# A change to a kernel

A Trainium2 kernel in raw Bass. Each change is traced through the code before it is run; then its result is given, and at the end why.

## The inputs

From the reference program:

~~~python
D_MODEL = 1024
BATCH = 1
SEQ = 256
DEPTH = 2
GRID_W = 64
CTX_LEN = 256
HEAD_DIM = 64
AXIS_DIM = HEAD_DIM // 2
ROPE_THETA = 10000.0
EPS = 1e-6
Q_BLOCK = 128
N_MOD = 6
GLA_HEADS = 4
GLA_DK = 64
GLA_DV = 128
GLA_GATE_RANK = 16
GLA_GATE_NORM = 16.0
GLA_CHUNK = 64
ATT_HEADS = 8
ATT_KV_HEADS = 2
SWA_HEADS = 16
SWA_KV_HEADS = 2
SWA_WINDOW = 128
MOE_GROUPS = 4
MOE_EXPERTS_PER_GROUP = 4
MOE_TOPK = 2
D_EXPERT = 256
EVEN_WIDTHS = (GLA_HEADS * GLA_DK, GLA_HEADS * GLA_DK, GLA_HEADS * GLA_DV, GLA_HEADS * GLA_DV,
               2 * GLA_GATE_RANK, ATT_HEADS * HEAD_DIM, ATT_KV_HEADS * HEAD_DIM, ATT_KV_HEADS * HEAD_DIM)
EVEN_IN = sum(EVEN_WIDTHS)
EVEN_MIX = GLA_HEADS * GLA_DV + ATT_HEADS * HEAD_DIM
ODD_Q = SWA_HEADS * HEAD_DIM
ODD_KV = SWA_KV_HEADS * HEAD_DIM
ODD_IN = ODD_Q + 2 * ODD_KV
ODD_MIX = ODD_Q
N_EVEN = (DEPTH + 1) // 2
N_ODD = DEPTH // 2
DEPTH_2 = 4
N_MIXERS = 4
RMS_EPS = 1e-6
NEG_INF = -1e30
TINY = 1e-30
A_HEADS = D_MODEL // HEAD_DIM
def setup_inputs(seed=0):
    out = dict(first_inputs(seed))
    for name, value in second_inputs(seed + 1).items():
        if name != "x":
            out[name + "_2"] = value
    return out
def setup_inputs(seed=0):
    import zlib
    import numpy as np
    out = dict(_drawn_inputs(seed))
    spreads = {}
    factors = {'norm_mix': 2.797,
     'gla_gate_b': 2.914,
     'gla_out_norm': 5.802,
     'att_q_norm': 8.0,
     'att_k_norm': 8.0,
     'swa_sink': 8.0,
     'swa_q_norm': 8.0,
     'swa_k_norm': 8.0,
     'router_group_b': 55.698,
     'router_expert_b': 18.489,
     'a_cmp_pos_k_2': 14.43,
     'b_sub_gain_2': 29.808,
     'norm_ffn': 3.551,
     'norm_post_2': 4.157}
    for name, (base, spread) in spreads.items():
        noise = np.random.default_rng([zlib.crc32(name.encode()), seed]).standard_normal(out[name].shape)
        drawn = base * np.exp(spread * noise) if base else spread * noise
        out[name] = jnp.asarray(drawn.astype(out[name].dtype))
    for name, factor in factors.items():
        out[name] = (out[name] * factor).astype(out[name].dtype)
    return out
~~~

## The kernel

This version passes the check below. Parts that the changes do not touch are left out, as marked.

~~~python
from contextlib import ExitStack
import numpy as np
import concourse.bass as bass
from concourse import mybir
F32 = mybir.dt.float32
F32R = mybir.dt.float32r
U32 = mybir.dt.uint32
ACT = mybir.ActivationFunctionType
ALU = mybir.AluOpType
AX = mybir.AxisListType
P = 128
S = 256
D = 1024
KT = D // P
LAT, CTX = 0, 1
NT = 2 * S // P
LT = S // P
HALF = 4 * 512
SLOTS = 3
# ... lines 20 to 22 left out
HD = 64
# ... lines 24 to 32 left out
NE, NG, EPG = 16, 4, 4
FE = 256
CMP_N, CMP_L, CMP_ST = (S - 32) // 16 + 1, 32, 16
LAMBDA_INIT = 0.8 - 0.6 * float(np.exp(-0.3))
IN_BLOCKS = {2: 7, 3: 8, 4: 7, 5: 8}
# ... lines 38 to 40 left out
def fields(table):
    at, out = 0, {}
# ... lines 43 to 46 left out
SMALL, N_SMALL = fields([
# ... lines 48 to 52 left out
CONST, N_CONST = fields([("ident", P), ("causal", LT * S), ("rope", LT * 64), ("diag2", P),
                         ("gla_masks", 2 * 7 * P)])
LATE, N_LATE = fields([("band", LT * 512), ("cmp_bias", LT * 16 * CMP_N), ("cmp_valid", LT * CMP_N)])
PHASE = max(2 * 7 * P, N_LATE)
DILATED, N_DILATED = fields([("dilated", 3 * LT * S), ("strict", LT * S)])
STREAM, N_CHUNKS = fields(
# ... lines 59 to 61 left out
def const_arrays():
# ... lines 63 to 68 left out
    row, col = (np.arange(S) // 64).astype(np.float32), (np.arange(S) % 64).astype(np.float32)
# ... lines 70 to 78 left out
    end = CMP_ST * np.arange(CMP_N) + CMP_L - 1
# ... lines 80 to 114 left out
def host_layout(a):
# ... lines 116 to 150 left out
    parts = {
# ... lines 152 to 162 left out
    for name, (lo, hi) in SMALL.items():
# ... lines 164 to 170 left out
class Banks:
    def __init__(self, banks, full, free):
        self.banks, self.full, self.free = banks, full, free
        self.fills = self.drains = 0
    def take(self, pe):
        n = self.fills
        if n >= len(self.banks):
            pe.wait_ge(self.free, n - len(self.banks) + 1)
        self.fills += 1
        return self.banks[n % len(self.banks)]
    def drained(self, pe, fills=None):
        fills = self.fills if fills is None else fills
        if fills:
            pe.wait_ge(self.free, fills)
    def filled_bank(self, eng):
        self.drains += 1
        eng.wait_ge(self.full, self.drains)
        return self.banks[(self.drains - 1) % len(self.banks)]
class Seen:
    def __init__(self, eng):
        self.eng, self.count = eng, {}
    def next(self, semaphore, n=1):
        self.count[semaphore.name] = self.count.get(semaphore.name, 0) + n
        self.eng.wait_ge(semaphore, self.count[semaphore.name])
def build_program(nc, d_x, d_ctx, d_w, d_small, d_post, d_const, d_late, d_dilated, d_out, layers=6):
    with ExitStack() as stack:
        def sb(name, *shape):
            return stack.enter_context(nc.sbuf_tensor(name, [P, *shape], F32))
        def sem(name):
            return stack.enter_context(nc.semaphore(name))
# ... lines 201 to 218 stand in the diff
        modA = sb("modA", 2, 2, KT, 2)
        cond = sb("cond", KT, 2)
        half_neg = sb("half_neg", 64)
# ... lines 222 to 228 stand in the diff
        def sm(name, pattern=None, **sizes):
            lo, hi = SMALL[name]
            v = small[:, lo:hi]
            return v.rearrange(pattern, **sizes) if pattern else v
        def cn(name):
            lo, hi = CONST[name]
            return const[:, lo:hi]
# ... lines 236 to 239 left out
        def late(name):
            lo, hi = LATE[name]
            return phase[:, lo:hi]
        band = late("band").rearrange("p (t k) -> p t k", t=LT)
        cmp_bias = late("cmp_bias").rearrange("p (t n) -> p t n", t=LT)
        cmp_valid = late("cmp_valid").rearrange("p (t n) -> p t n", t=LT)
        dilated = rows[:, 0:3 * LT * S].rearrange("p (g t k) -> p g t k", g=3, t=LT)
        strict = rows[:, 3 * LT * S:4 * LT * S].rearrange("p (t k) -> p t k", t=LT)
        gate_rows = rows[:, :].rearrange("p (s n) -> p s n", s=2)
        x_loaded, small_loaded, const_loaded = sem("x_loaded"), sem("small_loaded"), sem("const_loaded")
        late_loaded, dilated_loaded, post_loaded = sem("late_loaded"), sem("dilated_loaded"), sem("post_loaded")
# ... lines 251 to 257 stand in the diff
        chunk_used = sem("chunk_used")
        a_full, a_free = sem("a_full"), sem("a_free")
        s_full, s_free = sem("s_full"), sem("s_free")
        v_full, v_free = sem("v_full"), sem("v_free")
        masks_loaded = sem("masks_loaded")
# ... lines 263 to 290 left out
        d_full, d_free = sem("d_full"), sem("d_free")
        dve_step = sem("dve_step")
        pool_step = sem("pool_step")
        out_done = sem("out_done")
        A = Banks(bank[0:4], a_full, a_free)
# ... lines 296 to 301 stand in the diff
              1: Z[:, 0:NT * 1280].rearrange("p (t n) -> p t n", t=NT),
              2: Z[:, 0:LT * 3632].rearrange("p (t n) -> p t n", t=LT),
              3: Z[:, 0:LT * 4096].rearrange("p (t n) -> p t n", t=LT),
              4: Z[:, 0:LT * 3584].rearrange("p (t n) -> p t n", t=LT),
              5: Z[:, 0:LT * 4096].rearrange("p (t n) -> p t n", t=LT)}
        zo = {T: Z[:, 0:T * D].rearrange("p (t n) -> p t n", t=T) for T in (2, 4)}
        def ar(lo, n):
            return arena[:, lo:lo + n]
        mod_bank, mod_turn_bank = bank[4], bank[5]
        mod_rows_early = scratch[0:2, 0:512].rearrange("p (j n) -> p j n", j=4)
        mod_rows_late = mix[0:2, 0:NT, 768:896]
# ... lines 313 to 360 left out
        def _(act):
            seen = Seen(act)
            def drain(*copies, func=ACT.Copy):
                b = A.filled_bank(act)
                for dst, src, scale, bias in copies:
                    f = func if bias is None else ACT.Identity
                    i = nc.scalar.activation(dst, src(b), f, scale=scale, bias=0.0 if bias is None else bias)
                i.then_inc(a_free, 1)
            mod_copies = [0]
            def mod_copy(rows, n=1):
                for _ in range(min(n, MOD_STEPS - mod_copies[0])):
                    mod_copies[0] += 1
                    act.wait_ge(mod_full, mod_copies[0])
                    nc.scalar.activation(rows, mod_bank[0:2, :].rearrange("p (j n) -> p j n", j=4), ACT.Copy).then_inc(mod_copied, 1)
# ... lines 375 to 377 left out
            def chunk_high(n, full=None):
                slot = n % SLOTS
                act.wait_ge(slot_full[slot], 16 * (n // SLOTS + 1) if full is None else full)
                for h in range(2):
                    half = slice(h * HALF // 2, (h + 1) * HALF // 2)
                    nc.scalar.activation(ring_high[:, slot, half], ring[:, slot, half], ACT.Copy).then_inc(high_ready, 1)
            def chunks_high(first, n):
                for c in range(n):
                    chunk_high(first + c)
            def sum_squares(src, T, wait):
                for t in range(T):
                    wait(t)
                    nc.scalar.activation(scratch[:, :], src[:, t, :], ACT.Square, accum_out=ss[:, t:t + 1]).then_inc(sumsq_ready, 1)
# ... lines 391 to 428 stand in the diff
                    drain((dst[:, j * per * T * P:(j + 1) * per * T * P], lambda b: b[:, :], scale, None))
            def gate_row_copies(T):
                for s in range(T // LT):
                    for h in range(2):
                        drain((gate_rows[:, s, h * 512:(h + 1) * 512], lambda b: b[:, :], 1.0, None))
                whole["gates", T] = A.drains
            def exp_probs(u, src, dst, n, wait=True):
                return nc.scalar.activation(dst, src, ACT.Exp, bias=nmax[:, n:n + 1], accum_out=sums[:, n:n + 1])
            def pT_out(u, width):
                drain((pT_ring[u % 3][:, 0:width], lambda b, w=width: b[:, 0:w], 1.0, None))
            def experts(i):
                T = NT if i == 0 else LT
                N = T * P
                base = NE * i
                def silu(e, parity, first):
                    for f in range(2):
# ... lines 445 to 447 left out
                        nc.scalar.activation(silu_g[parity][:, f, 0:N], bank[f][:, 0:N], ACT.Silu).then_inc(g_free, 1)
                first = STREAM[f"experts{i}"][0]
# ... lines 450 to 465 left out
                per = 6 // SLOTS * 16
# ... lines 467 to 470 left out
            def route_exps(i):
                for _ in range(2):
                    seen.next(route_in)
                    src = route_buf[0] if _ == 0 else route_buf[1]
                    T = NT if i == 0 else LT
                    nc.scalar.activation(src[:, 0:4 * T], src[:, 0:4 * T], ACT.Exp).then_inc(route_out, 1)
            def modulate(i, which, T, split=None):
                features(T, lambda k, s: (modA[:, i, which, k, s:s + 1], modT[:, 48 * i + 24 * which + k, s:s + 1]), split)
            def wait_x(t):
                seen.next(x_ready)
            def first_layer(i):
                T = NT if i == 0 else LT
                sum_squares(x, NT, (lambda t: act.wait_ge(x_loaded, 32)) if i == 0 else wait_x)
# ... lines 484 to 506 stand in the diff
                if i == 0:
                    seen.next(mod_ready)
                modulate(i, 1, T, "experts")
                route_exps(i)
                experts(i)
                gate_row_copies(T)
                whole["gates2", i] = A.drains
            def gla():
                for dst, scale in ((qT, QSCALE), (kT, 1.0)):
                    for f in range(2):
                        drain((dst[:, f, :], lambda b: b[:, :], scale, None))
                drain((lrT[0:32, :], lambda b: b[0:32, :], 1.0, None))
# ... lines 519 to 522 left out
                nc.scalar.activation(X[1], X[1], ACT.Ln, bias=1.0).then_inc(gate_soft, 1)
                for n in range(len(LEVELS) + 1):
                    seen.next(expo_in)
                    nc.scalar.activation(X[n % 2], X[n % 2], ACT.Exp, scale=1.0 / GLA_GATE_NORM).then_inc(expo_out, 1)
                    if n >= 2:
                        mod_copy(mod_rows_late, MOD_LEVEL)
                for d in range(2):
                    drain((kst[:, d].rearrange("p f j k -> p (f j k)"), lambda b: b[:, :], 1.0, None))
                for d in range(2):
                    drain(*[(state[64 * o:64 * o + 64, d].rearrange("p f (o v) -> p f o v", o=2)[:, :, o, :],
                             lambda b, o=o: b[64 * o:64 * o + 64, :].rearrange("p (f o v) -> p f o v", f=2, o=2)[:, :, o, :], 1.0, None)
                            for o in range(2)])
                act.wait_ge(a_free, whole["z", 0])
# ... lines 536 to 538 left out
            def attention_heads(i):
                if i == 0:
                    q_features(aq, 4, NT, QSCALE)
                    for v in range(2):
                        drain((ak[:, v * 512:(v + 1) * 512], lambda b: b[:, :], 1.0, None))
# ... lines 544 to 553 left out
                else:
                    q_features(aq, 8, LT, QSCALE)
                    for v in range(2):
                        drain((ak[:, v * 512:(v + 1) * 512], lambda b: b[:, :], 1.0, None))
                    n_u = LT * 16
                    for u in range(n_u + 3):
                        if u >= 3:
                            pT_out(u - 3, 512)
                        if u < n_u:
                            seen.next(max_ready)
                            exp_probs(u, s_ring[u % 3][:, 0:512], p_ring[u % 3][:, 0:512], u)
                            nc.scalar.activation(esink[:, u:u + 1], sm("sink")[:, u % 16:u % 16 + 1], ACT.Exp,
                                                 bias=nmax[:, u:u + 1]).then_inc(probs_ready, 1)
            def second_layer(i):
# ... lines 568 to 574 stand in the diff
                {2: sparse, 3: differential, 4: dilated_heads, 5: stick}[i]()
                lo, hi = {2: (2560, 3584), 3: (3072, 4096), 4: (2560, 3584), 5: (3072, 4096)}[i]
                for t in range(LT):
                    n = nc.scalar.activation(zs[i][:, t, lo:hi], zs[i][:, t, lo:hi], ACT.Silu)
# ... lines 579 to 585 stand in the diff
            def sparse():
                q_features(aq, 8, LT, QSCALE)
                q_features(ak, 8, LT, 1.0)
                for src in range(2):
                    for j in range(2):
                        dst = pairs[src]
                        drain(*[(dst[lo:lo + 64, 2 * j:2 * j + 2, :],
                                 lambda b, lo=lo, o=o: b[lo:lo + 64, :].rearrange("p (h m o) -> p h m o", h=2, o=2)[:, :, :, o],
                                 1.0, None) for o, lo in ((0, 0), (1, 64))])
                whole["pairs"] = A.drains
                act.wait_ge(a_free, whole["z", 2])
                nc.scalar.activation(gates.rearrange("p (t n) -> p t n", t=LT), zs[2][:, :, 3584:3632], ACT.Exp,
                                     scale=-1.0).then_inc(cmp_out, 1)
                seen.next(cmp_in)
                nc.scalar.activation(gelu_t[0:60, :], gelu_t[0:60, :], ACT.Exp, scale=-1.0).then_inc(cmp_out, 1)
                for src in range(2):
                    for kt in range(2):
# ... lines 603 to 605 left out
                        else:
                            for hk in range(4):
                                dst = hidT_v[:, kt, hk, :, 0:CMP_N]
                                n = nc.scalar.activation(dst, b[:, hk * CMP_N:(hk + 1) * CMP_N].unsqueeze(1).broadcast_to([P, 4, CMP_N]), ACT.Copy)
                        n.then_inc(a_free, 1)
                drain((kcmpT[:, :], lambda b: b[:, 0:60], 1.0, None))
# ... lines 612 to 616 left out
                n.then_inc(a_free, 1)
                for qt in range(LT):
                    seen.next(cmp_in)
                    nc.scalar.activation(cmp_s[:, :], cmp_s[:, :], ACT.Exp).then_inc(cmp_out, 1)
                    drain((cmpT[:, :], lambda b: b[:, :], 1.0, None))
# ... lines 622 to 655 left out
            def stick():
# ... lines 657 to 660 left out
                for u in range(n_u + 3):
                    if u >= 3:
                        pT_out(u - 3, P * ((u - 3) // 16 + 1))
                    if u < n_u:
# ... lines 665 to 669 left out
                        nc.scalar.activation(mag, mag, ACT.Ln, bias=1.0).then_inc(soft_out, 1)
# ... lines 671 to 681 left out
        @block.tensor
        def _(pe):
            seen = Seen(pe)
            def chunk():
                n = len(tenancy)
                pe.wait_ge(slot_full[n % SLOTS], 16 * (n // SLOTS + 1))
# ... lines 688 to 699 stand in the diff
                return nc.tensor.matmul(out, left[1], right[0], start=False, stop=stop)
            half_count = [0]
            def chunk_done(ins):
                half_count[0] += 1
                ins.then_inc(chunk_used, 1)
                tenancy[-1][1:] = [chunk_used, half_count[0]]
            def chunk_done_with(pool):
                tenancy[-1][1:] = [pool.full, pool.fills]
# ... lines 708 to 732 left out
            def mod_late(n):
                for _ in range(min(n, MOD_STEPS - mod_steps[0])):
                    mod_step(mod_rows_late)
            def transposes(src, T):
                per = 4 // T
                for j in range(KT // per):
                    b = A.take(pe)
                    for n in range(per):
                        for t in range(T):
# ... lines 742 to 782 stand in the diff
            def project_small(T, w, N):
                hT = hT4 if T == 4 else hT2
                b = A.take(pe)
                for t in range(T):
                    for k in range(KT):
                        i = nc.tensor.matmul(b[:, t * N:(t + 1) * N], hT[:, k, t * P:(t + 1) * P], w[:, k, :],
                                             start=(k == 0), stop=(k == KT - 1))
                i.then_inc(a_full, 1)
            def gate_row_products(i, T, which):
                for s in range(T // LT):
                    for h in range(2):
# ... lines 794 to 798 left out
                        m.then_inc(a_full, 1)
            def head_features(src, n_ft, T):
                per = 4 // T
                for j in range(n_ft // per):
# ... lines 803 to 806 left out
                    i.then_inc(a_full, 1)
            def attend(n_u, score, turn, weigh, lag_events, lead=2):
                pT_at = {}
                for step in range(n_u + lead + 1):
                    if step < n_u:
                        score(step)
                    if lead <= step < n_u + lead:
# ... lines 814 to 816 left out
                        turn(u, b).then_inc(a_full, 1)
                        pT_at[u] = A.fills
                    if step > lead:
                        A.drained(pe, pT_at[step - lead - 1])
# ... lines 821 to 825 left out
            def gla():
# ... lines 827 to 832 left out
                i.then_inc(a_full, 1)
                A.drained(pe)
# ... lines 835 to 843 left out
                def pair_products(blocks):
                    banks = [V.take(pe) for _ in range(2)]
# ... lines 846 to 854 left out
                for s in range(2):
                    at = [slice(s * S + j * P, s * S + (j + 1) * P) for j in range(2)]
# ... lines 857 to 875 left out
                for d in range(2):
# ... lines 877 to 881 left out
                    i.then_inc(a_full, 1)
                A.drained(pe)
                for d in range(2):
# ... lines 885 to 889 left out
                    i.then_inc(a_full, 1)
                A.drained(pe)
                V.drained(pe)
# ... lines 893 to 909 left out
            def first_attention(i):
                if i == 0:
# ... lines 912 to 915 left out
                    A.drained(pe)
                    q4 = aq.rearrange("p (f t) -> p f t", f=4)
                    k4 = ak[:, 0:1024].rearrange("p (v t) -> p v t", v=2)
                    for s in range(2):
                        keys = 512 if s == 0 else 256
                        k0 = 0 if s == 0 else S
                        def score(u):
                            h, qt = u % 8, u // 8
                            b = bank[4 + u % 2]
                            nc.tensor.matmul(b[:, 0:keys], q4[rows_of(h), h // 2, s * S + qt * P:s * S + (qt + 1) * P],
                                             k4[rows_of(h), h // 4, k0:512], start=True, stop=True).then_inc(raw_full, 1)
# ... lines 927 to 939 left out
                else:
# ... lines 941 to 944 left out
                    A.drained(pe)
# ... lines 946 to 964 left out
            def router(i, T):
                hT = hT4 if T == 4 else hT2
# ... lines 967 to 973 left out
            def experts(i):
                T = NT if i == 0 else LT
                N = T * P
                hT = hT4 if T == 4 else hT2
                base = NE * i
                d_base = 0 if i == 0 else NE * NT * 2
                A.drained(pe)
                SC.drained(pe)
                V.drained(pe)
                half0 = half_count[0]
                first, low0 = len(tenancy), 2 * splits[0]
# ... lines 985 to 989 left out
                def parts(c, low, k):
                    pe.wait_ge(low_ready, low)
# ... lines 992 to 1018 left out
                def low(c):
                    return low0 + 2 * (c + 1)
                per = 2 * T
# ... lines 1022 to 1034 left out
                for q in range(3 * NE):
                    tenancy.append([slot(q), d_full, d_base + NE * per])
                pe.wait_ge(g_free, 2 * (base + NE))
                pe.wait_ge(u_free, 2 * (base + NE))
                pe.wait_ge(d_free, d_base + NE * per)
            def first_layer(i):
                T = NT if i == 0 else LT
                if i == 0:
# ... lines 1043 to 1058 stand in the diff
                transposes(mix, T)
# ... lines 1060 to 1067 stand in the diff
                router(i, T)
                experts(i)
                gate_row_products(i, T, 5)
# ... lines 1071 to 1086 stand in the diff
                seen.next(heads_ready)
                kd = kdup.rearrange("p (t f n) -> p t f n", t=LT, f=8)
                head_features(lambda t, f: kd[:, t, f, :], 8, LT)
                cd = cdup
                head_features(lambda t, f: cd[:, t, f * P:(f + 1) * P], 8, LT)
                for src in range(2):
                    b = V.take(pe)
                    seen.next(cmp_blk)
                    for c in range(2):
                        w = chunk().rearrange("p (l n) -> p l n", l=8)
# ... lines 1097 to 1104 left out
                for src in range(2):
                    for kt in range(2):
                        b = A.take(pe)
                        nc.tensor.transpose(b[:, 0:60], hidden[0:60, src * 256 + kt * P:src * 256 + (kt + 1) * P],
                                            ident[0:60, 0:60]).then_inc(a_full, 1)
                A.drained(pe)
# ... lines 1111 to 1115 left out
                i.then_inc(a_full, 1)
# ... lines 1117 to 1121 left out
                i.then_inc(a_full, 1)
                A.drained(pe)
                q8 = aq.rearrange("p (f t) -> p f t", f=8)
                for qt in range(LT):
                    banks = [SC.take(pe) for _ in range(2)]
# ... lines 1127 to 1135 left out
                    i.then_inc(a_full, 1)
                    A.drained(pe)
# ... lines 1138 to 1153 left out
                def weigh(u):
# ... lines 1155 to 1157 left out
                    for br in range(2):
                        for j in range(qt + 1):
                            col = 1792 + 512 * br + (h // 4) * HD
# ... lines 1161 to 1166 left out
            def differential():
# ... lines 1168 to 1170 left out
                A.drained(pe)
# ... lines 1172 to 1190 left out
            def dilated_heads():
# ... lines 1192 to 1194 left out
                A.drained(pe)
# ... lines 1196 to 1217 left out
            def stick():
# ... lines 1219 to 1221 left out
                A.drained(pe)
# ... lines 1223 to 1248 left out
        def _(dve):
# ... lines 1250 to 1252 left out
            def signal(ins, semaphore):
                ins.then_inc(semaphore, 1)
                own[semaphore.name] = own.get(semaphore.name, 0) + 1
# ... lines 1256 to 1268 left out
            def chunk_low(n, ready=None):
                slot = n % SLOTS
                if ready is None:
                    splits[0] += 1
                    ready = 2 * splits[0]
                for h in range(2):
                    half = slice(h * HALF // 2, (h + 1) * HALF // 2)
                    dve.wait_ge(high_ready, ready + (h - 1))
                    ve.tensor_tensor(ring_low[:, slot, half], ring[:, slot, half], ring_high[:, slot, half],
                                     ALU.subtract).then_inc(low_ready, 1)
# ... lines 1279 to 1290 stand in the diff
                inv_root(T, ss[:, 0:T], D)
                for t in range(T):
                    signal(ve.tensor_scalar(mix[:, t, :], x[:, t, :], rstd[:, t:t + 1], None, ALU.mult), normed_ready)
            def modulation(lo, hi, scaled):
                seen.next(mod_turned)
                then(ve.tensor_tensor(modT[:, lo:hi, :], mod_turn_bank[:, 2 * lo:2 * hi].rearrange("p (m s) -> p m s", s=2),
                                      over(sm("mod_b")[:, lo:hi], 2), ALU.add))
                for i, which in scaled:
                    col = 48 * i + (8, 32)[which]
                    gain = sm(("norm_mix", "norm_ffn")[which])[:, i * KT:(i + 1) * KT]
# ... lines 1301 to 1324 left out
            def heads_first():
                dve.wait_ge(a_free, whole["z", 0])
# ... lines 1327 to 1338 left out
            def heads_second():
                dve.wait_ge(a_free, whole["z", 1])
# ... lines 1341 to 1357 left out
            def gla():
                for d in range(2):
                    for f in range(2):
                        b = vbank()
                        at = slice((2 * d + f) * 512, (2 * d + f + 1) * 512)
                        bias = sm("gate_b")[:, 2 * d + f:2 * d + f + 1]
# ... lines 1364 to 1369 left out
                for d in range(2):
                    for f in range(2):
                        for s in range(2):
                            lo = (2 * d + f) * 512 + s * S
# ... lines 1374 to 1457 left out
            def attention_first():
                for s in range(2):
                    keys = 512 if s == 0 else 256
                    def out(u):
                        qt = u // 8
                        b = vbank()
                        at = s * 16 + qt * 8
# ... lines 1465 to 1478 left out
            def attention_second():
                dve.wait_ge(late_loaded, 16)
                then(ve.tensor_scalar(neg_sink, sm("sink"), -1.0, None, ALU.mult))
                def out(u):
                    b = vbank()
                    at = u - 7
# ... lines 1485 to 1505 left out
            def routing(i, T):
                L = route[:, 0:20 * T].rearrange("p (t n) -> p t n", t=T)
                gl, el = L[:, :, 0:4], L[:, :, 4:20]
                at = [96]
# ... lines 1510 to 1519 left out
                bias = sm("router_b")[:, 20 * i:20 * i + 20]
# ... lines 1521 to 1563 left out
            def experts(i):
                T = NT if i == 0 else LT
                N = T * P
                base, per = NE * i, 2 * T
                d_base = 0 if i == 0 else NE * NT * 2
                comb_flat = comb.rearrange("p e t -> p (e t)")
                def gate(e, parity):
# ... lines 1571 to 1575 left out
                    for f in range(2):
                        dve.wait_ge(u_free, e * 2 + (f + 1))
                        ve.tensor_copy(hid_high[parity][:, f, 0:N], hid[parity][:, f, 0:N]).then_inc(hid_high_ready, 1)
# ... lines 1579 to 1582 left out
                def add(e, n, first):
                    for t in range(T):
                        for h in range(2):
                            c = t * 2 + h
                            dst = mix[:, t, h * 512:(h + 1) * 512]
# ... lines 1588 to 1590 left out
                            if first:
                                ve.tensor_scalar(dst, src, w, None, ALU.mult).then_inc(d_free, 1)
                            else:
                                dve.wait_ge(d_free, n + (c + 1 - per))
                                ve.scalar_tensor_tensor(dst, src, w, dst, ALU.mult, ALU.add).then_inc(d_free, 1)
                first = STREAM[f"experts{i}"][0]
# ... lines 1597 to 1603 left out
                low0 = 2 * splits[0]
# ... lines 1605 to 1617 left out
                with dve.Fori(1, NE // 2 - 1) as j:
                    pair(j, lambda c: chunk_low(first + c, j * 12 + (low0 + 2 * (c - 6) - 12)))
                splits[0] += 6 * (NE // 2 - 2)
                pair(NE // 2 - 1, lambda c: chunk_low(first + c + 6 * (NE // 2 - 2)), last=True)
                chunk_low(first + 3 * NE - 1)
                add(NE - 1, d_base + (NE - 1) * per, False)
                dve.wait_ge(d_free, d_base + NE * per)
            def first_layer(i):
                T = NT if i == 0 else LT
# ... lines 1627 to 1638 stand in the diff
                chunks_low(STREAM[f"experts{i}"][0], SLOTS)
                features_low("experts", T)
                routing(i, T)
                experts(i)
                dve.wait_ge(a_free, whole["gates2", i])
                residual(T, mix, 1)
            def second_layer(i):
                norm_rows(LT)
                chunks_low(STREAM[f"in{i}"][0], SLOTS)
                features_low("project", LT)
                chunks_low(STREAM[f"in{i}"][0] + SLOTS, 2 * IN_BLOCKS[i] - SLOTS)
                dve.wait_ge(a_free, whole["z", i])
                {2: sparse, 3: differential, 4: dilated_heads, 5: stick}[i]()
                lo, hi = {2: (2560, 3584), 3: (3072, 4096), 4: (2560, 3584), 5: (3072, 4096)}[i]
# ... lines 1653 to 1666 left out
            def biased(u, bias, slope, maps, split=False):
                nk = bias.shape[1]
                dst = s_ring[u % 3][:, 0:maps * nk].rearrange("p (m k) -> p m k", m=maps)
# ... lines 1670 to 1679 left out
            def sparse():
# ... lines 1681 to 1694 left out
                dve.wait_ge(a_free, whole["pairs"])
# ... lines 1696 to 1716 left out
                for qt in range(LT):
                    sc = cmp_s.rearrange("p (h n) -> p h n", h=16)
                    dve.wait_ge(late_loaded, 16)
                    for odd in range(2):
                        b = SC.filled_bank(dve)
                        dst, bias = (v.rearrange("p (h o n) -> p h o n", o=2, n=CMP_N)[:, :, odd, :] for v in (cmp_s, cmp_bias[:, qt, :]))
# ... lines 1723 to 1737 left out
                def out(u):
# ... lines 1739 to 1747 left out
                    dst = mix[:, qt, h0 * HD:(h0 + 4) * HD].rearrange("p (h d) -> p h d", h=4)
# ... lines 1749 to 1865 left out
        def _(pool):
# ... lines 1867 to 1869 left out
            def inv_root(dst, src, n):
                seen.next(meansq_ready)
                nc.gpsimd.tensor_tensor(dst[:, 0:n], src[:, 0:n], half_neg[:, 0:n], ALU.pow).then_inc(rstd_ready, 1)
            def rows_inv_root(T):
                inv_root(rstd, ss, T)
            def load_post(i, x_tiles):
                if x_tiles:
                    pool.wait_ge(x_ready, x_tiles)
                pool.dma_start(post_row[:, :], d_post[i - 2:i - 1, :].broadcast_to([P, D])).then_inc(post_loaded, 16)
# ... lines 1879 to 1902 left out
        def _(sp):
# ... lines 1904 to 1908 left out
            def load(n):
# ... lines 1910 to 1912 left out
                if n >= SLOTS:
                    sp.wait_ge(*tenancy[n - SLOTS][1:])
                sp.dma_start(ring[:, slot, :], d_w[n]).then_inc(slot_full[slot], 16)
            def expert_loads(i):
                first, half0, d_base = moe_at[i]
                base, per = NE * i, 2 * (NT if i == 0 else LT)
# ... lines 1919 to 1927 left out
                def load_c(c):
                    prev = first + c - SLOTS
                    if c >= SLOTS:
                        sp.wait_ge(*used(*order[c - SLOTS]))
# ... lines 1932 to 1936 left out
                with sp.Fori(2, NE // 2) as j:
                    for q in range(6):
                        c = 5 + 6 + q
                        kind, e, kh = order[c - SLOTS]
# ... lines 1941 to 1944 left out
                for c in range(3 * NE):
                    kind, e, kh = order[c]
# ... lines 1947 to 1960 left out
def kernel(**inputs):
# ... lines 1962 to 1966 left out
    for name in ("x", "ctx", "weights", "small", "norm_post", "const", "late", "dilated"):
        arrays[name + "_dram"] = laid[name]
        aps.append(nc.dram_tensor(name + "_dram", laid[name].shape, F32, kind="ExternalInput").ap())
    aps.append(nc.dram_tensor("out_dram", (S, D), F32, kind="ExternalOutput").ap())
# ... lines 1971 to 1973 left out
~~~

## The check

Each version is built for the chip and then run in the instruction-level simulator with its race detector on. The run must end, and the outputs must be finite and agree with the reference within bounds. A version can fail by a data race, a semaphore race, a deadlock, NaN or inf, wrong values, a read of memory that it has not written, or a refusal by the build. The simulator fills memory that was never written with NaN and refuses most reads of bytes that still belong to an earlier tile.

## Change 1, to the kernel above

~~~diff
--- before.py
+++ after.py
@@ -201,18 +201,17 @@
         def shared(dtype):
             return [nc.sbuf_tensor(f"{name}_{dtype.name}", [P, *shape], dtype)
                     for name, shape in (("x", (NT, D)), ("ring", (SLOTS, HALF)), ("hT", (KT * 2 * S,)),
-                                        ("Z", (NT * 2336,)), ("mix", (NT, D)))]
+                                        ("Z", (NT * 2336,)), ("mix", (NT, D)), ("arena", (8200,)))]
         bank = [stack.enter_context(nc.psum_tensor(f"bank{i}", [P, 512], F32)) for i in range(8)]
         with ExitStack() as zone:
-            x, ring, hT_flat, Z, mix = (zone.enter_context(t) for t in shared(F32))
-        x_r, ring_low, hT_r, Z_r, mix_r = (stack.enter_context(t) for t in shared(F32R))
+            x, ring, hT_flat, Z, mix, arena = (zone.enter_context(t) for t in shared(F32))
+        x_r, ring_low, hT_r, Z_r, mix_r, arena_r = (stack.enter_context(t) for t in shared(F32R))
         ring_high = stack.enter_context(nc.sbuf_tensor("ring_high", [P, SLOTS, HALF], F32R))
         rows = sb("rows", 2 * D)
         const = sb("const", N_CONST - 2 * 7 * P)
         phase = sb("phase", PHASE)
         small = sb("small", N_SMALL)
         post_row = sb("post_row", D)
-        arena = sb("arena", 8200)
         scratch = sb("scratch", 1024)
         stat = sb("stat", 768)
         modT = sb("modT", 2 * 48, 2)
@@ -222,7 +221,8 @@
         hT4 = hT_flat[:, :].rearrange("p (k t) -> p k t", k=KT)
         hT2 = hT_flat[:, 0:KT * S].rearrange("p (k t) -> p k t", k=KT)
         hT_spare = hT_flat[:, KT * S:]
-        split_at = {"experts": (Z_r[:, 0:KT * 2 * S], Z_r[:, KT * 2 * S:2 * KT * 2 * S]),
+        split_at = {"first": (arena_r[:, 0:KT * 2 * S], arena_r[:, KT * 2 * S:2 * KT * 2 * S]),
+                    "experts": (Z_r[:, 0:KT * 2 * S], Z_r[:, KT * 2 * S:2 * KT * 2 * S]),
                     "project": (x_r[:, LT:NT, :].rearrange("p t n -> p (t n)"), mix_r[:, LT:NT, :].rearrange("p t n -> p (t n)"))}
         def split_views(name, T):
             return [v[:, 0:KT * T * P].rearrange("p (k t) -> p k t", k=KT) for v in split_at[name]]
@@ -251,7 +251,6 @@
         slot_full = [sem(f"slot_full{s}") for s in range(SLOTS)]
         high_ready = sem("high_ready")
         low_ready = sem("low_ready")
-        act_high = sem("act_high")
         act_low = sem("act_low")
         hid_high_ready = sem("hid_high_ready")
         hid_ready = sem("hid_ready")
@@ -296,6 +295,7 @@
         SC = Banks(bank[4:6], s_full, s_free)
         V = Banks(bank[6:8], v_full, v_free)
         whole = {}
+        split_drains = []
         tenancy = []
         moe_at = {}
         zs = {0: Z[:, :].rearrange("p (t n) -> p t n", t=NT),
@@ -391,38 +391,42 @@
                     seen.next(sumsq_ready)
             def features(T, scale_bias=None, split=None):
                 per = 4 // T
-                def high(j):
-                    act.wait_ge(a_free, A.drains - (KT // per - 1 - j))
-                    nc.scalar.activation(split_views(split, T)[0][:, j * per:(j + 1) * per, :],
-                                         (hT4 if T == 4 else hT2)[:, j * per:(j + 1) * per, :], ACT.Copy).then_inc(act_high, 1)
+                hT = hT4 if T == 4 else hT2
                 for j in range(KT // per):
-                    copies = []
+                    parts = []
                     for n in range(per):
-                        k = j * per + n
-                        if scale_bias is None:
-                            hT = hT4 if T == 4 else hT2
-                            copies.append((hT[:, k, :], lambda b, n=n: b[:, n * T * P:(n + 1) * T * P], 1.0, None))
-                            continue
                         for s in range(T // LT):
-                            scale, bias = scale_bias(k, s)
-                            hT = hT4 if T == 4 else hT2
-                            lo = n * T * P + s * S
-                            copies.append((hT[:, k, s * S:(s + 1) * S], lambda b, lo=lo: b[:, lo:lo + S], scale, bias))
-                    drain(*copies)
-                if split:
-                    for j in range(KT // per):
-                        high(j)
-            def projected(dst, T, widths, split=None):
-                col = 0
-                last = 0 if split is None else split + 2 * len(widths)
-                for n, w in enumerate(widths):
-                    if split is not None and split + 2 * n + 3 < last:
-                        chunk_high(split + 2 * n + 3)
+                            k = j * per + n
+                            scale, bias = scale_bias(k, s) if scale_bias else (1.0, None)
+                            func = ACT.Copy if bias is None else ACT.Identity
+                            bias = 0.0 if bias is None else bias
+                            parts.append((k, slice(s * S, (s + 1) * S), n * T * P + s * S, func, scale, bias))
+                    b = A.filled_bank(act)
+                    if split:
+                        high = split_views(split, T)[0]
+                        for k, at, lo, func, scale, bias in parts:
+                            nc.scalar.activation(high[:, k, at], b[:, lo:lo + S], func, scale=scale, bias=bias)
+                        split_drains.append(A.drains)
+                    for k, at, lo, func, scale, bias in parts:
+                        n = nc.scalar.activation(hT[:, k, at], b[:, lo:lo + S], func, scale=scale, bias=bias)
+                    n.then_inc(a_free, 1)
+            def projected(blocks, first=None):
+                n_chunks = sum(w // 256 for _, _, w in blocks)
+                start, made = 0, SLOTS
+                for dst, T, w in blocks:
+                    end = start + w // 256
+                    if first is not None and w == 512 and start + SLOTS == made < n_chunks:
+                        chunk_high(first + made)
+                        made += 1
                     for t in range(T):
-                        drain((dst[:, t, col:col + w], lambda b, w=w: b[:, 0:w], 1.0, None))
-                    if split is not None and split + 2 * n + 4 < last:
-                        chunk_high(split + 2 * n + 4)
-                    col += w
+                        drain((dst(t), lambda b, w=w: b[:, 0:w], 1.0, None))
+                    while first is not None and made < min(end + SLOTS, n_chunks):
+                        chunk_high(first + made)
+                        made += 1
+                    start = end
+            def columns(dst, T, widths):
+                at = [sum(widths[:n]) for n in range(len(widths))]
+                return [(lambda t, c=c, w=w: dst[:, t, c:c + w], T, w) for c, w in zip(at, widths)]
             def q_features(dst, n_ft, T, scale):
                 per = 4 // T
                 for j in range(n_ft // per):
@@ -484,23 +488,23 @@
                 if i == 0:
                     mod_copy(mod_rows_early, MOD_EARLY)
                     seen.next(mod_ready)
-                modulate(i, 0, NT)
+                chunks_high(STREAM[f"in{i}"][0], SLOTS)
+                modulate(i, 0, NT, "first")
                 if i == 0:
-                    projected(zs[0], NT, [512, 512, 512, 512, 256])
+                    projected(columns(zs[0], NT, [512, 512, 512, 512, 256]), STREAM["in0"][0])
                     drain((zs[0][:, :, 2304:2336], lambda b: b[:, 0:NT * 32].rearrange("p (t n) -> p t n", t=NT), 1.0, None))
                 else:
-                    for t in range(NT):
-                        drain((zs[1][:, t, 1024:1280], lambda b: b[:, 0:256], 1.0, None))
-                    projected(zs[1], LT, [512, 512])
+                    projected([(lambda t: zs[1][:, t, 1024:1280], NT, 256)] + columns(zs[1], LT, [512, 512]), STREAM["in1"][0])
                 whole["z", i] = A.drains
                 if i == 0:
                     gla()
                     attention_heads(0)
                 else:
                     attention_heads(1)
-                features(T)
+                chunks_high(STREAM[f"out{i}"][0], SLOTS)
+                features(T, split="first")
                 gate_row_copies(T)
-                projected(zo[T], T, [512, 512])
+                projected(columns(zo[T], T, [512, 512]), STREAM[f"out{i}"][0])
                 whole["y", i] = A.drains
                 chunks_high(STREAM[f"experts{i}"][0], SLOTS)
                 sum_squares(x, T, wait_x)
@@ -568,7 +572,7 @@
                 sum_squares(x, LT, wait_x)
                 chunks_high(STREAM[f"in{i}"][0], SLOTS)
                 features(LT, lambda k, s: (sm("norm_pre", "p (l k) -> p l k", l=4)[:, i - 2, k:k + 1], None), "project")
-                projected(zs[i], LT, [512] * IN_BLOCKS[i], STREAM[f"in{i}"][0])
+                projected(columns(zs[i], LT, [512] * IN_BLOCKS[i]), STREAM[f"in{i}"][0])
                 if i == 2:
                     drain((zs[2][:, :, 3584:3632], lambda b: b[:, 0:LT * 48].rearrange("p (t n) -> p t n", t=LT), 1.0, None))
                 whole["z", i] = A.drains
@@ -579,7 +583,7 @@
                 n.then_inc(z_act_ready, 1)
                 chunks_high(STREAM[f"out{i}"][0], SLOTS)
                 features(LT, split="project")
-                projected(zo[2], LT, [512, 512], STREAM[f"out{i}"][0])
+                projected(columns(zo[2], LT, [512, 512]), STREAM[f"out{i}"][0])
                 act.wait_ge(a_free, A.drains)
                 whole["y", i] = A.drains
                 sum_squares(zo[2], LT, lambda t: None)
@@ -688,12 +692,12 @@
                 tenancy.append([n % SLOTS, None, None])
                 return ring[:, n % SLOTS, :]
             splits = [0]
-            def split_chunk():
+            def split_chunk(rows_per):
                 n = len(tenancy)
                 splits[0] += 1
                 pe.wait_ge(low_ready, 2 * splits[0])
                 tenancy.append([n % SLOTS, None, None])
-                return [v[:, n % SLOTS, :].rearrange("p (k n) -> p k n", k=4) for v in (ring_high, ring_low)]
+                return [v[:, n % SLOTS, :].rearrange("p (k n) -> p k n", k=rows_per) for v in (ring_high, ring_low)]
             def split_product(out, left, right, start, stop):
                 nc.tensor.matmul(out, left[0], right[0], start=start, stop=False)
                 nc.tensor.matmul(out, left[0], right[1], start=False, stop=False)
@@ -742,41 +746,25 @@
                             i = nc.tensor.transpose(b[:, (n * T + t) * P:(n * T + t + 1) * P],
                                                     src[:, t, (j * per + n) * P:(j * per + n + 1) * P], ident)
                     i.then_inc(a_full, 1)
-            def project(T, n_chunks, quarter=False, wide=None):
-                hT = hT4 if wide or T == 4 else hT2
-                for n in range(n_chunks):
-                    banks = []
-                    for kh in range(1 if quarter else 2):
-                        kn = 8 if quarter else 4
-                        w = chunk().rearrange("p (k n) -> p k n", k=kn)
-                        N = HALF // kn
-                        last = quarter or kh == 1
-                        for t in range(T):
-                            if kh == 0:
-                                banks.append(A.take(pe))
-                            for k in range(kn):
-                                i = nc.tensor.matmul(banks[t][:, 0:N], hT[:, kn * kh + k, t * P:(t + 1) * P], w[:, k, :],
-                                                     start=(kh == 0 and k == 0), stop=(last and k == kn - 1))
+            def project(name, T, blocks):
+                hT = split_views(name, T)
+                low0 = seen.count.get("act_low", 0)
+                for n, (tiles, w) in enumerate(blocks):
+                    banks = [A.take(pe) for _ in range(tiles)]
+                    rows_per = KT // (w // 256)
+                    for k0 in range(0, KT, rows_per):
+                        last = k0 + rows_per == KT
+                        high, low = split_chunk(rows_per)
+                        for t in range(tiles):
+                            for k in range(rows_per):
+                                ready = low0 + (k0 + k) * T // 4 + 1
+                                if n == 0 and t == 0 and ready > seen.count.get("act_low", 0):
+                                    seen.next(act_low)
+                                i = split_product(banks[t][:, 0:w], [v[:, k0 + k, t * P:(t + 1) * P] for v in hT],
+                                                  (high[:, k, :], low[:, k, :]), k0 + k == 0, k0 + k == KT - 1)
                             if last:
                                 i.then_inc(a_full, 1)
                         if last:
-                            chunk_done_with(A)
-                        else:
-                            chunk_done(i)
-            def project_split(n_blocks):
-                seen.next(act_low, KT // 2)
-                hT = split_views("project", LT)
-                for n in range(n_blocks):
-                    banks = [A.take(pe) for _ in range(LT)]
-                    for kh in range(2):
-                        w = split_chunk()
-                        for t in range(LT):
-                            for k in range(4):
-                                i = split_product(banks[t][:, :], [v[:, 4 * kh + k, t * P:(t + 1) * P] for v in hT],
-                                                  [v[:, k, :] for v in w], kh == 0 and k == 0, kh == 1 and k == 3)
-                            if kh == 1:
-                                i.then_inc(a_full, 1)
-                        if kh == 1:
                             chunk_done_with(A)
                         else:
                             chunk_done(i)
@@ -1043,16 +1031,13 @@
                     mod_early()
                 seen.next(normed_ready, NT)
                 transposes(mix, NT)
-                A.drained(pe)
                 if i == 0:
-                    project(NT, 4)
-                    project(NT, 1, quarter=True)
+                    project("first", NT, [(NT, 512)] * 4 + [(NT, 256)])
                     project_small(NT, sm("lr_w", "p (k n) -> p k n", k=KT), 32)
                     A.drained(pe)
                     gla()
                 else:
-                    project(NT, 1, quarter=True)
-                    project(LT, 2, wide=True)
+                    project("first", NT, [(NT, 256)] + [(LT, 512)] * 2)
                     A.drained(pe)
                 first_attention(i)
                 V.drained(pe)
@@ -1060,8 +1045,7 @@
                 if i == 0:
                     seen.next(mod_ready)
                 gate_row_products(i, T, 2)
-                A.drained(pe)
-                project(T, 2)
+                project("first", T, [(T, 512)] * 2)
                 seen.next(normed_ready, T)
                 transposes(mix, T)
                 A.drained(pe)
@@ -1071,16 +1055,14 @@
             def second_layer(i):
                 seen.next(normed_ready, LT)
                 transposes(mix, LT)
-                A.drained(pe)
-                project_split(IN_BLOCKS[i])
+                project("project", LT, [(LT, 512)] * IN_BLOCKS[i])
                 if i == 2:
                     project_small(LT, sm("gl_w", "p (k n) -> p k n", k=KT), 48)
                 A.drained(pe)
                 {2: sparse, 3: differential, 4: dilated_heads, 5: stick}[i]()
                 seen.next(mix_ready, LT)
                 transposes(mix, LT)
-                A.drained(pe)
-                project_split(2)
+                project("project", LT, [(LT, 512)] * 2)
             def sparse():
                 z = zs[2]
                 head_features(lambda t, f: z[:, t, f * P:(f + 1) * P], 8, LT)
@@ -1279,12 +1261,14 @@
             def chunks_low(first, n):
                 for c in range(n):
                     chunk_low(first + c)
+            features_split = [0]
             def features_low(name, T):
                 per = 4 // T
                 high, low = split_views(name, T)
                 for j in range(KT // per):
                     ks = slice(j * per, (j + 1) * per)
-                    seen.next(act_high)
+                    dve.wait_ge(a_free, split_drains[features_split[0]])
+                    features_split[0] += 1
                     signal(ve.tensor_tensor(low[:, ks, :], (hT4 if T == 4 else hT2)[:, ks, :], high[:, ks, :], ALU.subtract), act_low)
             def norm_rows(T):
                 seen.next(sumsq_ready, T)
@@ -1627,12 +1611,21 @@
                 norm_rows(NT)
                 if i == 0:
                     modulation(0, 4 * MOD_EARLY, [(0, 0)])
+                first, n = STREAM[f"in{i}"][0], (9, 5)[i]
+                chunks_low(first, SLOTS)
+                features_low("first", NT)
+                chunks_low(first + SLOTS, n - SLOTS)
+                if i == 0:
                     heads_first()
                     gla()
                     attention_first()
                 else:
                     heads_second()
                     attention_second()
+                first = STREAM[f"out{i}"][0]
+                chunks_low(first, SLOTS)
+                features_low("first", T)
+                chunks_low(first + SLOTS, 4 - SLOTS)
                 dve.wait_ge(a_free, whole["y", i])
                 residual(T, zo[T], 0)
                 norm_rows(T)
~~~

### Trace

1. Hunks in order.
- Allocation: `arena` moves into `shared` (F32, plus alias `arena_r`).
- `split_at["first"]`: `arena_r` columns 0:4096 high, 4096:8192 low.
- `act_high` removed; `split_drains` added.
- ACT `features`: high and hT both come from PSUM.
- `projected(blocks, first)` and `columns` replace the old form; new callers in `first_layer`.
- PE: `split_chunk(rows_per)`, one `project`, several `A.drained(pe)` gone.
- DVE: `features_low` waits on `a_free`; `first_layer` gains `chunks_low` and `features_low`.

2. Allocation. `zone` holds six F32 tensors and closes; the same list is then entered in F32R. Same shapes, order and 4-byte size give the same addresses. Arena was one 8200-column tensor and still is one, so the total is unchanged. 2*KT*2*S = 8192 <= 8200, so both halves are in bounds.

3. `features`, T=4. per=1, so each j has two parts: (k=j, 0:256, lo 0) and (k=j, 256:512, lo 256). For T=2, per=2: n=0 gives lo 0, n=1 gives lo 256, both with slice 0:256. The values match the old copies. High is func(scale*b+bias) stored F32R, hT the same stored F32, and low = hT - high stays consistent. All are ScalarE PSUM reads with SBUF writes, which is legal. `n` is rebound only after its loop. `a_free` rises on the last write, after both reads of the bank; the Trainium skill's PSUM page calls the ScalarE queue strict FIFO, so the last completion covers the earlier ones.

4. Does DVE wait for the right count? `filled_bank` raises `A.drains`, that value is appended, and the closing increment brings `a_free` to it. ACT is traced before DVE, so the list is full. ACT split calls per first layer: "first", "first", "experts"; DVE calls `features_low` in that order, 8 or 4 entries each, with T=NT, T, T on both sides. Layers 2 to 5 give "project" twice; the second DVE call is in omitted lines but already paired with `act_high` in the same order. The index stays aligned.

5. PE waits on `act_low`. T=4: ready = low0+k+1, eight signals. T=2: k*2//4+1 = 1,1,2,2,3,3,4,4, four signals. In block 0, t=0 walks all k over both chunks, so the full 8 or 4 are seen. At layer 1's first block (NT, 256), rows_per=8 also covers k=0..7. The later count needs the expert section to use `seen`; those lines are left out, though the old `seen.next(act_low, KT // 2)` had the same need. The key "act_low" equals the created name.

6. Removed `A.drained(pe)`: can project read unfinished high? `act_low` k follows `a_free` k, which follows the high write. `project_small` reads fp32 hT after all act_low values, which imply every hT drain. Closed by `dve.wait_ge(a_free, split_drains[...])`.

7. Chunk counts. in0: 2*4+1 = 9; DVE n=9; PE makes 8+1. in1: 1+2+2 = 5 on all three. out: 4 on all three. View shapes: w=512 gives k=4, n=512; w=256 gives k=8, n=256, matching the old quarter layout.

8. Ring order for in0 on ACT. chunks 0,1,2 high; block 0: start 0, made 3, so chunk 3 before the drains. It needs chunk 0 released by `chunk_done` at the first half, which PE reaches before needing any drain. After the drains min(5,9) makes chunk 4, whose slot needs chunk 1, released by A fills. Block 1 (middle): start 2, made 5, chunk 5 needs chunk 2, a first half; then chunk 6. Block 2: chunk 7, then 8, made 9. Block 3: 9<9 is false. Block 4 uses chunk 8. No cycle.

9. in1. Block 0 has w=256: four drains, then chunk 3 (needs chunk 0). Block 1: start 1, made 4, chunk 4 needs chunk 1, a first half. Done. out: chunk 3 before the drains of block 0, needing chunk 0. Done. DVE does three lows, the feature lows, then the rest, which fits ACT: chunks_high, features, projected. PE's first product needs low of chunk 0 and act_low 1, both reachable.

10. Ring reuse. High of chunk n+3 waits `slot_full`, whose DMA waits for PE's use of n, which followed low of n, which followed high of n. Thus ring, ring_low and ring_high are all ordered. `STREAM["in0"]` and its relatives are in omitted lines; experts offsets imply such entries, but the names cannot be confirmed. `low_ready` shifts equally for PE and DVE: 2*splits at the expert entry adds 26 for layer 0 on both sides.

11. Bank takes. After 8 transpose fills, project takes four banks, waiting `a_free` up to 8. The eight ACT drains of `features` wait only for `a_full` from the transposes, so they do not wait on project. On the out path, fills are transposes, gate rows, project; ACT drains in that order.

12. Arena lifetimes at in0. GLA drains to `qT` follow `a_full` from GLA matmuls that PE issues after project. DVE `heads_first` waits `whole["z", 0]`, later than every project fill. `heads_second` does likewise with `whole["z", 1]`. Reads of high and low are over by then, since matmuls complete in program order.

13. Arena at out. May high overwrite live aq, ak or probabilities? ACT waits for the transpose of mix, PE issues it after all weigh products and `V.drained(pe)`, and DVE writes low after its own attention work. At layer 1, PE transposes follow the experts, and DVE's own norm follows its expert reads. Those orders hold.

14. Is any arena region set once at the start, such as zeros around the diagonal blocks of `state`? `gla` copies only those blocks, so something else may supply the rest. The place of `state` and its memset are left out. If Pool cleared it early within the arena, this change would corrupt it or race. The printed lines do not show that, so this stays an open risk.

15. Earlier high writes elsewhere. "experts" high goes into Z while transposes continue; the last reader of y is DVE's `residual`, before the norm that feeds those transposes. "project" high goes into x tiles 2:4 and low into mix tiles 2:4; their readers in layer 1 precede, and PE's earlier project precedes its later transposes. No race.

16. Precision. Three fp32r products replace fp32, as in later layers and experts; the dropped low*low term is small. A router choice could flip only on a near tie.

17. Weighing. No printed line gives a fault. The riskiest new access is the ACT write of `arena_r` high in the out phase, closed by PE's transposes coming after attention and `V.drained(pe)`. What remains is unseen one-time arena initialisation and stream names. The forecast is that the version passes.

Verdict before the run: it passes the check (chance of passing: 73 in 100).

### Result

The version passed the check.

## Why change 1 passed

A near version failed with a data race:

~~~text
RaceCondition: Single-core race (core 0)
READ(hT_float32) without proper synchronization with prior op WRITE(hT_float32) which is Activation instruction #18, but this READ is only synchronized with Activation instructions through #17.
Prior Instruction I-87 : ACT Activation out=[dt.float32@hT_float32_set:[[4096, 128], [1, 256]]] in=[dt.float32@bank0_set:[[512, 128], [1, 256]], dt.float32@modT_set:[[192, 128], [1, 1]], dt.float32@modA_set:[[64, 128], [1, 1]], 0] func=ActivationFunctionType.Identity 
[cut]
~~~

From that version to this one:

~~~diff
--- before.py
+++ after.py
@@ -252,5 +252,4 @@
         high_ready = sem("high_ready")
         low_ready = sem("low_ready")
-        act_high = sem("act_high")
         act_low = sem("act_low")
         hid_high_ready = sem("hid_high_ready")
@@ -297,4 +296,5 @@
         V = Banks(bank[6:8], v_full, v_free)
         whole = {}
+        split_drains = []
         tenancy = []
         moe_at = {}
@@ -406,6 +406,6 @@
                         high = split_views(split, T)[0]
                         for k, at, lo, func, scale, bias in parts:
-                            n = nc.scalar.activation(high[:, k, at], b[:, lo:lo + S], func, scale=scale, bias=bias)
-                        n.then_inc(act_high, 1)
+                            nc.scalar.activation(high[:, k, at], b[:, lo:lo + S], func, scale=scale, bias=bias)
+                        split_drains.append(A.drains)
                     for k, at, lo, func, scale, bias in parts:
                         n = nc.scalar.activation(hT[:, k, at], b[:, lo:lo + S], func, scale=scale, bias=bias)
@@ -1262,4 +1262,5 @@
                 for c in range(n):
                     chunk_low(first + c)
+            features_split = [0]
             def features_low(name, T):
                 per = 4 // T
@@ -1267,5 +1268,6 @@
                 for j in range(KT // per):
                     ks = slice(j * per, (j + 1) * per)
-                    seen.next(act_high)
+                    dve.wait_ge(a_free, split_drains[features_split[0]])
+                    features_split[0] += 1
                     signal(ve.tensor_tensor(low[:, ks, :], (hT4 if T == 4 else hT2)[:, ks, :], high[:, ks, :], ALU.subtract), act_low)
             def norm_rows(T):
~~~

The easiest place to break is the DVE subtraction `low = hT - high` in `features_low`, because ACT now writes `high` first and `hT` second from one PSUM bank. The message below counts a wait as covering only the Activation instructions up to a given one, which here is the one carrying the increment. In this version the only increment in the loop is `n.then_inc(a_free, 1)` on the last `hT` write. DVE waits `dve.wait_ge(a_free, split_drains[features_split[0]])`, with `A.drains` recorded per step, so both halves are finished.

The near version put `n.then_inc(act_high, 1)` on the last `high` write and DVE did `seen.next(act_high)`. For T=4, step j=0 has two `high` writes, then two `hT` writes. The message fits: Activation #18 writes 256 columns of `hT_float32` from `bank0` with Identity, while the read is covered only through #17. The reader is cut from the message; it is likely the DVE `tensor_tensor`.

The old kernel could use `act_high`, since `high(j)` ran after waiting on `a_free` and read `hT` itself. PE is covered by `act_low`, which DVE raises after that wait. The simulator pass covers this version; a chip run is not run.

The trace in hindsight. The forecast was right. Step 3 decided it, placing `a_free` on the last write; step 4 matched the recorded counts (8 or 4 entries per call), and step 6 closed PE's reads with the same wait.

Step 8 is false in "which PE reaches before needing any drain": block 0 takes four banks and waits for `a_free` 5 to 8, the `features` drains, which precede chunk 3 on ACT. Its conclusion of no cycle stands.

Step 14 (initialisation of `state`) and the `STREAM` names in step 10 rested on left-out lines, as did the second DVE call in step 4; the pass settles these for the simulator. Step 17 named the `arena_r` write as riskiest rather than this wait.

To carry over. When a change makes one engine write two buffers in turn from one source, check that the consumer of both waits on the increment attached to the last write, not the one between them.
